# A change to a kernel

A Trainium2 kernel in raw Bass. Each change is traced through the code before it is run; then its result is given, and at the end why.

## The inputs

From the reference program:

~~~python
D_MODEL = 2048
BATCH = 1
SEQ = 256
DEPTH = 2
DEC_BATCH = 8
DEC_SEQ = 8
PAST_LEN = 2048
PAGE_SIZE = 128
N_MIXERS = 2
N_POOL_LAYERS = (DEPTH + 1) // 2
N_MLSTM_LAYERS = DEPTH // 2
POOL_WINDOWS = (2, 4, 8, 16)
N_POOL_GROUPS = len(POOL_WINDOWS)
POOL_GROUP_DIM = D_MODEL // N_POOL_GROUPS
POOL_BUF = max(POOL_WINDOWS) - 1
MLSTM_HEADS = 4
QK_DIM = D_MODEL // 2
V_DIM = D_MODEL
QK_HEAD_DIM = QK_DIM // MLSTM_HEADS
V_HEAD_DIM = V_DIM // MLSTM_HEADS
MLSTM_IN_DIM = 2 * QK_DIM + 2 * V_DIM + 2 * MLSTM_HEADS
CHUNK = 64
GATE_CAP = 15.0
D_FF = 4 * D_MODEL
EPS = 1e-6
kernel_name = "hybrid_pool_mlstm_decoder_step"
_drawn_inputs = setup_inputs
def setup_inputs(seed: int = 0) -> dict:
    key = jax.random.key(seed)
    ks = jax.random.split(key, 20)
    nrm = jax.random.normal
    f32 = jnp.float32
    b_i = 0.1 * nrm(ks[10], (N_MLSTM_LAYERS, MLSTM_HEADS), f32)
    b_f = jnp.linspace(3.0, 6.0, MLSTM_HEADS, dtype=f32)[None, :] + 0.1 * nrm(ks[11], (N_MLSTM_LAYERS, MLSTM_HEADS), f32)
    return {
        "x_prompt": nrm(ks[0], (BATCH, SEQ, D_MODEL), f32),
        "x_sample": nrm(ks[1], (DEC_BATCH, DEC_SEQ, D_MODEL), f32),
        "state_pool": nrm(ks[2], (N_POOL_LAYERS, DEC_BATCH, POOL_BUF, D_MODEL), f32),
        "state_mlstm_C": 0.05 * nrm(ks[3], (N_MLSTM_LAYERS, DEC_BATCH, MLSTM_HEADS, QK_HEAD_DIM, V_HEAD_DIM), f32),
        "state_mlstm_n": 0.1 * nrm(ks[4], (N_MLSTM_LAYERS, DEC_BATCH, MLSTM_HEADS, QK_HEAD_DIM), f32),
        "state_mlstm_m": nrm(ks[5], (N_MLSTM_LAYERS, DEC_BATCH, MLSTM_HEADS), f32),
        "norm_mix": 1.0 + 0.02 * nrm(ks[6], (DEPTH, D_MODEL), f32),
        "norm_ffn": 1.0 + 0.02 * nrm(ks[7], (DEPTH, D_MODEL), f32),
        "norm_final": 1.0 + 0.02 * nrm(ks[8], (D_MODEL,), f32),
        "pool_w": nrm(ks[9], (N_POOL_LAYERS, N_POOL_GROUPS, POOL_GROUP_DIM, POOL_GROUP_DIM), f32) * POOL_GROUP_DIM ** -0.5,
        "pool_scale": 1.0 + 0.02 * nrm(ks[12], (N_POOL_LAYERS, D_MODEL), f32),
        "mlstm_w_in": nrm(ks[13], (N_MLSTM_LAYERS, D_MODEL, MLSTM_IN_DIM), f32) * D_MODEL ** -0.5,
        "mlstm_b_gate": jnp.concatenate([b_i, b_f], axis=-1),
        "mlstm_head_norm": 1.0 + 0.02 * nrm(ks[14], (N_MLSTM_LAYERS, V_DIM), f32),
        "mlstm_w_out": nrm(ks[15], (N_MLSTM_LAYERS, V_DIM, D_MODEL), f32) * V_DIM ** -0.5,
        "ffn_w_up": nrm(ks[16], (DEPTH, D_MODEL, D_FF), f32) * D_MODEL ** -0.5,
        "ffn_w_down": nrm(ks[17], (DEPTH, D_FF, D_MODEL), f32) * D_FF ** -0.5,
    }
def setup_inputs(seed=0):
    import zlib
    import numpy as np
    out = dict(_drawn_inputs(seed))
    spreads = {}
    factors = {}
    for name, (base, spread) in spreads.items():
        noise = np.random.default_rng([zlib.crc32(name.encode()), seed]).standard_normal(out[name].shape)
        drawn = base * np.exp(spread * noise) if base else spread * noise
        out[name] = __import__('jax').numpy.asarray(drawn.astype(out[name].dtype))
    for name, factor in factors.items():
        out[name] = (out[name] * factor).astype(out[name].dtype)
    return out
~~~

## The kernel

This version passes the check below. Parts that the changes do not touch are left out, as marked.

~~~python
from contextlib import ExitStack
import numpy as np
import concourse.bass as bass
from concourse import mybir
F32 = mybir.dt.float32
F32R = mybir.dt.float32r
ACT = mybir.ActivationFunctionType
ALU = mybir.AluOpType
P = 128
D = 2048
KT = D // P
TP, NSEQ, TS = 256, 8, 8
# ... lines 13 to 21 left out
CH = KT // CK
# ... lines 23 to 31 left out
HEADS, DK, DV = 4, 256, 512
# ... lines 33 to 72 left out
def between(h, c):
# ... lines 74 to 77 left out
    pieces = [("turn", h + 1, t) for t in range(TT)] + [None, ("score", h + 1, 0)]
    return pieces[c - 2] if h + 1 < HEADS and c - 2 < len(pieces) else None
def fill_list():
    out = [("cols", 0, 0)] + [("turn", 0, t) for t in range(TT)] + [("score", 0, 0)]
    for h in range(HEADS):
        for b in range(NSEQ):
            out += [between(h, b)] if between(h, b) else []
            out.append(("upd", h, b))
    return out
FILL = {f: n + 1 for n, f in enumerate(fill_list())}
ACT_FILL = {f: n + 1 for n, f in enumerate([f for f in fill_list() if f[0] in ("turn", "updp")])}
DVE_FILL = {f: n + 1 for n, f in enumerate([f for f in fill_list() if f[0] not in ("turn", "updp")])}
# ... lines 90 to 111 left out
def build(nc, A, O):
    with ExitStack() as ctx:
        def sb(name, shape, dt=F32, where=ctx):
            return where.enter_context(nc.sbuf_tensor(name, shape, dt))
# ... lines 116 to 118 left out
        def sem(name):
            return ctx.enter_context(nc.semaphore(name))
# ... lines 121 to 125 left out
        one = sb("one", [P, 1])
# ... lines 127 to 160 left out
            with ExitStack() as r2:
                gw_raw = sb("gw_raw", [P, KT, 2 * HEADS], F32, r2)
                gw = sb("gw", [P, KT, 96 + HEADS], F32R, r2)
            with ExitStack() as r2:
                scan_p = [head_rows(f"scan_p{i}", [P + TP], r2) for i in range(2)]
                scan_s = [head_rows(f"scan_s{i}", [NSEQ, 4 + TS], r2) for i in range(2)]
                gates = head_rows("gates", [R_ALL], r2)
                pad_ = sb("pad_", [P, 1400 - R_ALL], F32, r2)
                grow = head_rows("grow", [T], r2)
                nbrow = head_rows("nbrow", [T], r2)
                mrow = head_rows("mrow", [T], r2)
                gz = head_rows("gz", [2, T], r2)
                gz_low = head_rows("gz_low", [2, T], r2)
            pad2 = sb("pad2", [P, 4608], F32, r)
            relu = sb("relu", [P, MT, T], F32, r)
            sq = sb("sq", [P, 2, T], F32, r)
            yrow = sb("yrow", [P, TT, D], F32, r)
        with ExitStack() as r:
            kvp = sb("kvp", [P, 2, DV + DK], F32, r)
            kvs = sb("kvs", [P, DV + DK], F32, r)
# ... lines 181 to 186 stand in the diff
            dec = sb("dec", [P, 2, BC - T - NS], F32, r)
            hs = sb("hs", [P, DV], F32, r)
            eb = hs[:, 0:448]
            qw = sb("qw", [P, 2, NS], F32, r)
            qs = sb("qs", [P, 2, NSEQ * GP + GP - TS], F32, r)
            qn = sb("qn", [P, 2, NS], F32, r)
            kw = sb("kw", [P, T], F32, r)
            rds = sb("rds", [P, NS], F32, r)
            dsum = sb("dsum", [P, P + NS], F32, r)
            nsum = sb("nsum", [P, 2, 1 + NSEQ], F32, r)
            cols = sb("cols", [P, 6, HEADS], F32, r)
        negm, EW, dec_row = gate_row[:, R_NEGM:R_E], gate_row[:, R_E:R_DEC], gate_row[:, R_DEC:R_WK]
        wk_row = gate_row[:, R_WK:R_ALL]
        rd, r2b, hss = rv, sqt, acc
        fin_gain = yT[:, 12:14, :].rearrange("p a t -> p (a t)")[:, 0:NC]
        s_half = yT[:, 14:16, :].rearrange("p a t -> p (a t)")[0:NS, 0:NC]
        s_pair = op_lo[:, :, 0:2 * NS]
        near = yT[:, 10, 0:MT * NSEQ * NEAR].rearrange("p (k r) -> p k r", r=NSEQ * NEAR)
        z_rows = yT[:, 11:16, :].rearrange("p a t -> p (a t)")[:, 0:TT * NC].rearrange("p (t n) -> p t n", n=NC)
# ... lines 206 to 209 left out
        X = [ctx.enter_context(nc.psum_tensor(f"X{i}", [P, 512], F32)) for i in range(4)]
# ... lines 211 to 245 left out
        pool_c = sem("pool_chain")
# ... lines 247 to 269 left out
        rows_in = sem("rows_in")
        eb_ok = sem("eb_ok")
        dec_ok = sem("dec_ok")
        filled = sem("filled")
        drained = sem("drained")
        drained_a = sem("drained_a")
        eb_exp = sem("eb_exp")
        prep_ok = sem("prep_ok")
        n_ok = sem("n_ok")
        x3_filled = sem("x3_filled")
        x3_read = sem("x3_read")
        qc_done = sem("qc_done")
        qs_ok = sem("qs_ok")
        att_s = sem("att_s")
        parts_set = sem("parts_set")
        hss_ok = sem("hss_ok")
        last_sq_ok = sem("last_sq_ok")
        ez_ok = sem("ez_ok")
        v3_hi_ok = sem("v3_hi_ok")
        v3_ok = sem("v3_ok")
# ... lines 290 to 295 stand in the diff
        r2_ok = sem("r2_ok")
        att_ok = sem("att_ok")
        att_hi_ok = sem("att_hi_ok")
        att_lo_ok = sem("att_lo_ok")
        y_ok = sem("y_ok")
        r_wide = sem("r_wide")
        fin_in = sem("fin_in")
        pair_ok = sem("pair_ok")
        sums_ok = sem("sums_ok")
        last_done = sem("last_done")
        half_ok = sem("half_ok")
        both_ok = sem("both_ok")
        sq_end = sem("sq_end")
        tail_inv = sem("tail_inv")
        tail_r = sem("tail_r")
        y_done = sem("y_done")
        w_up = [A["ffn_w_up"][i].rearrange("(c t p) n -> c p t n", t=CK, p=P) for i in range(2)]
        w_down = [A["ffn_w_down"][i].rearrange("(s c t p) n -> s c p t n", c=CH, t=CK, p=P) for i in range(2)]
        w_qkvo = A["mlstm_w_in"][0].rearrange("(c t p) n -> c p t n", t=CK, p=P)
        w_out = A["mlstm_w_out"][0].rearrange("(c t p) n -> c p t n", t=CK, p=P)
# ... lines 316 to 325 left out
        def half_of(h):
            return slice(NS * (h % 2), NS * (h % 2) + NS)
        def quarter_of(h, g, n):
            q = (2 * (h % 2) + g + n) % 4
            return slice(q * GP, (q + 1) * GP)
# ... lines 331 to 360 left out
        def _(sp):
# ... lines 362 to 365 left out
            def row_load(t):
                src = A["x_prompt"][0, t * P:(t + 1) * P, :] if t < 2 else A["sample_rows"]
                sp.dma_start(xrow[:, t, :], src).then_inc(x_in[t], 16)
# ... lines 369 to 382 left out
            def load(s, c, src):
                sp.wait_ge(w_lo_ok, chunk_no(s, c) - RING + 1)
                sp.dma_start(w_raw[:, c % RING], src).then_inc(w_in[c % RING], 16)
# ... lines 386 to 392 left out
            def state_store(h, b):
# ... lines 394 to 396 left out
                else:
                    sp.wait_ge(drained, DVE_FILL["upd", h, b])
# ... lines 399 to 474 left out
        def _(pool):
            n_chain = [0]
            def link(ins):
                n_chain[0] += 1
                ins.then_inc(pool_c, 1)
                pool.wait_ge(pool_c, n_chain[0])
# ... lines 481 to 489 left out
            def draw(g):
# ... lines 491 to 510 left out
                link(pool.tensor_tensor(own, own, ident[0:NS, 0:NS], ALU.subtract))
                two = band[:, g, 0:2 * BT].rearrange("p (a n) -> p a n", n=BT)[:, :, 0:P]
                pool.tensor_tensor(two, two, bc(ident[:, :], [P, 2, P]), ALU.subtract).then_inc(band_drawn, 1)
# ... lines 514 to 569 left out
            def hidden_tiles(first, s, k0):
                for m in range(MT):
# ... lines 572 to 577 left out
                    pool.tensor_tensor(lo, sq[:, m % 2:m % 2 + 1], hi.bitcast(F32), ALU.subtract).then_inc(a_lo_ok, 1)
# ... lines 579 to 586 left out
            for n, (hi, lo) in enumerate(GATE_COLS):
                pool.tensor_tensor(gw[:, :, lo:lo + HEADS], gw_raw[:, :, n * HEADS:(n + 1) * HEADS],
                                   gw[:, :, hi:hi + HEADS].bitcast(F32), ALU.subtract).then_inc(gw_lo_ok, 1)
# ... lines 590 to 612 left out
            link(pool.tensor_tensor(gates[:, R_E:R_WI], nbrow[:, :], mrow[:, :], ALU.subtract))
            link(pool.tensor_tensor(gates[:, R_WI:R_DEC].rearrange("h (b t) -> h b t", t=TS), m0b, seqs(mrow), ALU.subtract))
            link(pool.tensor_scalar(gates[:, R_DEC:R_DEC + 1], last_p, -1.0, None, ALU.mult))
            link(pool.tensor_tensor(gates[:, R_DEC + 1:R_DEC + 1 + NSEQ], m0[:, :], last_s, ALU.subtract))
            link(pool.tensor_tensor(gates[:, R_WK:R_WK + TP], grow[:, 0:TP], last_p.broadcast_to([HEADS, TP]), ALU.subtract))
            link(pool.tensor_tensor(seqs(gates, R_WK), seqs(grow),
                                    last_s.unsqueeze(2).broadcast_to([HEADS, NSEQ, TS]), ALU.subtract))
            link(pool.tensor_tensor(mnew[:, 0:1], last_p, nbrow[:, TP - 1:TP], ALU.subtract))
            link(pool.tensor_tensor(mnew[:, 1:], last_s, seqs(nbrow)[:, :, TS - 1], ALU.subtract))
            link(pool.memset(cols[:, :, :], 0.0))
            link(pool.memset(qs[:, :, :], 0.0))
            pool.memset(ST[:, 384:512], 0.0).then_inc(rows_ok, 1)
            with nc.allow_non_contiguous_dma("36 values"):
                pool.dma_start(O["m_prompt"][0].rearrange("b h -> h b"), mnew[:, 0:1]).then_inc(outs, 16)
                pool.dma_start(O["m_sample"][0].rearrange("b h -> h b"), mnew[:, 1:]).then_inc(outs, 16)
            def rows_of(h):
                if h:
                    pool.wait_ge(x3_read, X3_USES[f"den{h - 1}"])
                    pool.wait_ge(dec_ok, h)
                pool.dma_start(gate_row[:, :], head_gates[h:h + 1, :].broadcast_to([P, R_ALL])).then_inc(rows_in, 16)
            pool.wait_ge(gates_exp, 1)
            pool.dma_start(head_gates, gates[:, :]).then_inc(rows_out, 16)
            pool.wait_ge(rows_out, 16)
# ... lines 636 to 641 stand in the diff
                s4 = qkv[:, sq_block(h):sq_block(h) + 4, :]
                link(pool.tensor_tensor(s4, att(h), att(h), ALU.mult))
                link(pool.tensor_tensor(s4[:, 0:2], s4[:, 0:2], s4[:, 2:4], ALU.add))
                if h:
                    pool.wait_ge(x3_filled, X3_USES[f"ms{h - 1}"])
                pool.tensor_tensor(hss[:, :], s4[:, 0], s4[:, 1], ALU.add).then_inc(hss_ok, 1)
            def keys_sum(h):
                pool.wait_ge(rows_in, 16 * (h + 1))
                for t in range(2):
                    link(pool.tensor_tensor(kw[:, :], qkv[:, head_block(h) + 2 + t, :], wk_row, ALU.mult))
                    for n in (128, 64, 32, 16, 8):
                        link(pool.tensor_tensor(kw[:, TP - n:TP], kw[:, TP - n:TP], kw[:, TP - 2 * n:TP - n], ALU.add))
                    runs = kw[:, TP - TS:T].rearrange("p (b t) -> p b t", t=TS)
                    for n in (4, 2):
                        link(pool.tensor_tensor(runs[:, :, 0:n], runs[:, :, 0:n], runs[:, :, n:2 * n], ALU.add))
                    link(pool.tensor_tensor(nsum[:, t, :], runs[:, :, 0], runs[:, :, 1], ALU.add))
            def normaliser(h):
                pool.wait_ge(dec_ok, h + 1)
                pool.wait_ge(prep_ok, h + 1)
                link(pool.tensor_tensor(nT[:, h], nT[:, h], bc(dec[:, h % 2, 0:1 + NSEQ], [P, 2, 1 + NSEQ]), ALU.mult))
                pool.tensor_tensor(nT[:, h], nT[:, h], nsum[:, :, :], ALU.add).then_inc(n_ok, 1)
                pool.wait_ge(n_ok, h + 1)
            keys_sum(0)
            normaliser(0)
            for h in range(HEADS):
                if h + 1 < HEADS:
                    rows_of(h + 1)
                if h:
                    head_squares(h - 1)
# ... lines 671 to 676 stand in the diff
            pool.wait_ge(hss_ok, HEADS)
            squares(2, MT * GROUPS + MT * S_OUT)
            ffn(1, S_FFN1)
            squares(3, MT * GROUPS + MT * (S_END - MT), KT - MT)
        @block.scalar
        def _(act):
            shift = [0] * RING
            def split(s, c):
                if isinstance(s, int) and s == S_OUT:
                    shift[:] = RING_SHIFT
                act.wait_ge(w_in[c % RING], (s * (CH // RING) + 2 + c // RING + 1 + shift[c % RING]) * 16)
                if isinstance(s, int) and s == S_OUT and c == RING - 1:
                    act.wait_ge(gemm, used(S_QKV + 7, CH - 1))
                else:
                    act.wait_ge(gemm, used_before(s, c))
                act.activation(w_hi[:, c % RING], w_raw[:, c % RING], ACT.Copy).then_inc(w_hi_ok, 1)
            def split_o(a):
                if a >= CH * HEADS:
                    return split(S_OUT, a - CH * HEADS)
                act.wait_ge(w_in[o_slot(a)], 16 * o_loads(a))
                act.wait_ge(gemm, o_used(a))
                act.activation(w_hi[:, o_slot(a)], w_raw[:, o_slot(a)], ACT.Copy).then_inc(w_hi_ok, 1)
            def split_pool(n):
# ... lines 700 to 702 left out
                act.activation(w_hi[:, n % RING], w_raw[:, n % RING], ACT.Copy).then_inc(w_hi_ok, 1)
# ... lines 704 to 722 left out
            def root(j, dst, src):
                act.wait_ge(r_inv, 2 * j)
                act.activation(dst, src, ACT.Sqrt).then_inc(r_ok, 1)
# ... lines 726 to 737 left out
            def op_split(j, k, scale):
                act.activation(op_hi[:, k, :], hT[:, k, :], ACT.Copy, scale=scale).then_inc(op_hi_ok, 1)
            def d_hi(g, i):
# ... lines 741 to 743 left out
                ins = act.activation(a_hi[:, k, 0:TP], X[i][:, 0:TP], ACT.Copy, scale=vec(V_MIX + k))
                if i == 0:
                    ins = act.activation(a_hi[:, k:k + MT, TP:T], sample_part(X[0]), ACT.Copy)
                ins.then_inc(d_hi_ok, 1)
            def xs_split(k):
                act.activation(xs_hi[:, k, 0:T], hT[:, k, :], ACT.Copy, scale=vec(V_MIX + k)).then_inc(xs_hi_ok, 1)
            def z_out(t):
# ... lines 751 to 753 left out
                act.activation(z_rows[rows, t, :], G[rows, Z_BANK[t], :], ACT.Copy, scale=rcol[rows, t:t + 1]).then_inc(z_act, 1)
# ... lines 755 to 760 left out
            act.activation(xs_hi[:, :, T:], near, ACT.Copy).then_inc(xs_hi_ok, 1)
# ... lines 762 to 820 left out
            for j in range(MT):
                s = S_QKV - MT + j
                slab(s, norm_op(s, 1, V_MIX + KT))
                if j == 0:
                    act.wait_ge(small_in, 48)
                    act.wait_ge(gw_lo_ok, 1)
                    for n, (hi, lo) in enumerate(GATE_COLS):
                        act.activation(gw[:, :, hi:hi + HEADS], gw_raw[:, :, n * HEADS:(n + 1) * HEADS],
                                       ACT.Copy).then_inc(gw_hi_ok, 1)
# ... lines 830 to 845 left out
            def prep(h, i):
                p = h % 2
                if i < TT:
                    act.wait_ge(filled, FILL["turn", h, i])
                    act.wait_ge(drained, DVE_FILL["cols", 0, 0])
                    if h == 0 and i == 0:
                        act.wait_ge(rows_out, 16)
                    rows = slice(0, P) if i < 2 else half_of(h)
                    to = kvp[:, i] if i < 2 else kvs[rows]
                    act.activation(to[:, 0:DV], X[0][rows, :], ACT.Copy)
                    act.activation(to[:, DV:], X[1][rows, 0:DK], ACT.Copy, scale=cols[rows, 2 * i + 1, h:h + 1]).then_inc(drained_a, 1)
                elif i == TT:
                    act.wait_ge(rows_in, 16 * (h + 1))
                    act.activation(dec[:, p, :], dec_row, ACT.Copy).then_inc(dec_ok, 1)
                    if h:
                        act.wait_ge(prep_ok, h)
                    if h > 1:
                        act.wait_ge(x2_turned, h - 1)
                    act.activation(eb[:, P:TP], negm[:, P:TP], ACT.Exp, bias=cols[:, 0, h:h + 1]).then_inc(eb_exp, 1)
                    act.wait_ge(eb_ok, h + 1)
                    diagonal = eb[:, 0:384].rearrange("p (a n) -> p a n", n=P)[:, 0:3:2, :]
                    act.activation(diagonal, diagonal, ACT.Exp).then_inc(eb_exp, 1)
                    act.activation(eb[half_of(h), 384:448], eb[half_of(h), 384:448], ACT.Exp).then_inc(eb_exp, 1)
            slab(S_QKV + 7, None, {i + 1: (lambda i=i: prep(0, i)) for i in range(TT + 1)})
            def root2(h):
                act.wait_ge(r2_inv, h + 1)
                act.activation(r2b[:, :], r2b[:, :], ACT.Sqrt).then_inc(r2_ok, 1)
            def group_hi(h, g):
                act.wait_ge(drained_a, ACT_FILL["turn", h, 2])
                act.wait_ge(parts_set, 1)
                if h:
                    act.wait_ge(filled, FILL["upd", h - 1, 4 * g + 3])
                src = quarter_of(h, g, 0)
                act.activation(v3[src, g, :], kvs[src, 0:DV], ACT.Copy).then_inc(v3_hi_ok, 1)
# ... lines 880 to 885 stand in the diff
                    act.wait_ge(filled, FILL["upd", h, b - 2])
                elif h:
                    act.wait_ge(filled, FILL["upd", h - 1, NSEQ - 2 + b])
                act.wait_ge(k3_ok, 2 * h + g + 1)
                act.activation(kwb[:, b % 2, :], k3[:, g, :].bitcast(F32), ACT.Copy,
                               scale=parts[:, (2 * h + g) % 4, b % 4:b % 4 + 1]).then_inc(kwb_ok, 1)
            def samples_kept(h):
                act.wait_ge(qc_done, NSEQ // 2 * (h + 1))
                if h + 1 < HEADS:
                    act.wait_ge(drained, DVE_FILL["score", h + 1, 0])
                act.activation(hs[:, :], X[2][:, :], ACT.Copy).then_inc(hs_kept, 1)
            def gate(h):
                act.wait_ge(evicted, tiles_out(S_O + h, MT - 1))
                z4 = qkv[:, z_block(h):z_block(h) + 4, :]
                act.activation(z4, z4, ACT.Sigmoid).then_inc(ez_ok, 1)
            def att_hi(k):
# ... lines 902 to 907 stand in the diff
                    samples_kept(h - 1)
                for c in range(CH):
                    split_o(CH * h + c + A_LEAD)
                    if c + 1 < NSEQ:
                        key(h, c + 1)
                    elif h + 1 < HEADS:
                        key(h + 1, 0)
                    if c == 1:
# ... lines 916 to 921 stand in the diff
                        act.wait_ge(filled, FILL["updp", h, 0])
                        n = ITEM[h, "prompt"]
                        if n >= C_SLOTS:
                            act.wait_ge(c_out[c_slot(h, "prompt")], 16 * (c_stores(h, "prompt") - 1))
                        act.activation(c_at[c_slot(h, "prompt")][:, 0], X[0][:, :], ACT.Copy)
                        act.activation(c_at[c_slot(h, "prompt")][:, 1], X[1][:, :], ACT.Copy).then_inc(drained_a, 1)
                    elif h + 1 < HEADS and 1 < c < TT + 4:
                        prep(h + 1, c - 2)
                    if h and c == 4:
                        root2(h - 1)
                    if h == HEADS - 1 and c >= 6:
                        act.wait_ge(hss_ok, h)
                        act.wait_ge(att_ok, h)
                        if c == CH - 1:
                            samples_kept(HEADS - 1)
                        for k in range(2 * (c - 6), 2 * (c - 5)):
                            att_hi(k)
            gate(HEADS - 1)
            def early():
                act.wait_ge(att_s, HEADS)
# ... lines 942 to 955 left out
            def sample_pairs():
                act.wait_ge(gemm, tile_done(S_END - MT - 1, MT - 1))
                for n, part in enumerate((a_hi, a_lo)):
                    act.activation(s_pair[:, :, n * NS:(n + 1) * NS], part[:, :, TP:T].bitcast(F32), ACT.Copy).then_inc(pair_ok, 1)
# ... lines 960 to 964 left out
            for n, t in enumerate(LAST_TILES):
                rows, r = slice(0, ROWS[t]), rcol[0:ROWS[t], t:t + 1]
                act.wait_ge(last_done, n + 1)
                if t == 2:
                    act.activation(s_half, G[NS:P, t, :], ACT.Copy).then_inc(half_ok, 1)
# ... lines 970 to 975 left out
        def _(v):
            n_chain = [0]
            def link(ins):
                n_chain[0] += 1
                ins.then_inc(dve, 1)
                v.wait_ge(dve, n_chain[0])
            def lo_of(slot):
                v.tensor_tensor(w_lo[:, slot], w_raw[:, slot], w_hi[:, slot].bitcast(F32), ALU.subtract).then_inc(w_lo_ok, 1)
# ... lines 984 to 1013 left out
            def inverse(j, dst, src, n):
                v.tensor_scalar(dst, src, 1.0 / n, EPS, ALU.mult, ALU.add).then_inc(r_inv, 1)
# ... lines 1016 to 1037 left out
            def xs_split(k):
                v.wait_ge(xs_hi_ok, (1, 2, 4, 5)[k])
                v.scalar_tensor_tensor(out=xs_lo[:, k, 0:T], in0=hT[:, k, :], scalar=vec(V_MIX + k),
                                       in1=xs_hi[:, k, 0:T].bitcast(F32), op0=ALU.mult, op1=ALU.subtract).then_inc(xs_lo_ok, 1)
            def d_lo(g, i):
                k, n = MT * g + i, MT * (g - 1) + TURN.index(i)
                v.wait_ge(d_hi_ok, n + 1)
                ins = v.scalar_tensor_tensor(out=a_lo[:, k, 0:TP], in0=X[i][:, 0:TP], scalar=vec(V_MIX + k),
                                             in1=a_hi[:, k, 0:TP].bitcast(F32), op0=ALU.mult, op1=ALU.subtract)
                if i == 0:
                    ins = v.tensor_tensor(a_lo[:, k:k + MT, TP:T], sample_part(X[0]), a_hi[:, k:k + MT, TP:T].bitcast(F32),
                                          ALU.subtract)
                ins.then_inc(d_lo_ok, 1)
            def op_split(j, k, col):
                v.wait_ge(op_hi_ok, KT * j + k + 1)
                v.scalar_tensor_tensor(out=op_lo[:, k, :], in0=hT[:, k, :], scalar=vec(col + k),
                                       in1=op_hi[:, k, :].bitcast(F32), op0=ALU.mult, op1=ALU.subtract).then_inc(op_lo_ok, 1)
# ... lines 1055 to 1060 left out
            v.tensor_tensor(xs_lo[:, :, T:], near, xs_hi[:, :, T:].bitcast(F32), ALU.subtract).then_inc(xs_lo_ok, 1)
# ... lines 1062 to 1212 left out
            def token_gates():
                v.wait_ge(filled, FILL["cols", 0, 0])
                v.tensor_copy(cols[:, :, :], X[0][:, 0:24].rearrange("p (a h) -> p a h", h=HEADS)).then_inc(drained, 1)
                v.wait_ge(drained, DVE_FILL["cols", 0, 0])
            def prep(h, i):
                p = h % 2
                if i == TT:
# ... lines 1220 to 1226 left out
                    v.scalar_tensor_tensor(out=eb[half_of(h), 384:448], in0=negm[half_of(h), TP:T], scalar=cols[half_of(h), 4, h:h + 1],
                                           in1=causal_s[half_of(h), :], op0=ALU.add, op1=ALU.add).then_inc(eb_ok, 1)
                elif i == TT + 1:
                    v.wait_ge(filled, FILL["score", h, 0])
                    v.wait_ge(eb_exp, 3 * h + 3)
                    v.scalar_tensor_tensor(out=ST[:, 0:384], in0=X[0][:, 0:384], scalar=QSCALE, in1=eb[:, 0:384],
                                           op0=ALU.mult, op1=ALU.mult)
                    for n in range(2):
                        ins = v.scalar_tensor_tensor(out=in_quarters(ST[half_of(h), 384:512])[:, n],
                                                     in0=by_quarter(X[0][half_of(h), 384:448])[:, n], scalar=QSCALE,
                                                     in1=by_quarter(eb[half_of(h), 384:448])[:, n], op0=ALU.mult, op1=ALU.mult)
                    ins.then_inc(drained, 1)
# ... lines 1239 to 1243 left out
                    v.wait_ge(drained, DVE_FILL["score", h, 0])
# ... lines 1245 to 1250 left out
                    v.tensor_tensor(dsum[:, 0:P], ST[:, P:TP], ST[:, TP:384], ALU.add)
                    link(v.tensor_tensor(dsum[:, P:], qn[:, 0, :], qn[:, 1, :], ALU.add))
                    for n in range(2):
                        part = by_quarter(dsum[half_of(h), P:])[:, n]
                        ins = v.tensor_tensor(part, part, in_quarters(ST[half_of(h), 384:512])[:, n], ALU.add)
# ... lines 1256 to 1258 left out
            def mean_square(h):
                v.wait_ge(x3_filled, X3_USES[f"ms{h}"])
                v.tensor_scalar(r2b[:, :], X[3][:, 0:T], 1.0 / DV, EPS, ALU.mult, ALU.add).then_inc(x3_read, 1)
                v.wait_ge(x3_read, X3_USES[f"ms{h}"])
                v.reciprocal(r2b[:, :], r2b[:, :]).then_inc(r2_inv, 1)
            def scaled(h):
                v.wait_ge(r2_ok, h + 1)
                link(v.tensor_tensor(att(h), att(h), bc(r2b[:, :], [P, 4, T]), ALU.mult))
            def gated(h):
                v.wait_ge(ez_ok, h + 1)
                z4 = qkv[:, z_block(h):z_block(h) + 4, :]
                v.tensor_tensor(att(h), att(h), z4, ALU.mult).then_inc(att_ok, 1)
            def a_lo_of(k):
                v.wait_ge(att_hi_ok, k + 1)
                v.scalar_tensor_tensor(out=a_lo[:, k, :], in0=qkv[:, KT + k, :], scalar=vec(V_HEAD + k),
                                       in1=a_hi[:, k, :].bitcast(F32), op0=ALU.mult, op1=ALU.subtract).then_inc(att_lo_ok, 1)
            def samples_out(h):
                v.wait_ge(x2_turned, h + 1)
                v.tensor_tensor(att(h)[:, :, TP:T], X[2][:, 0:4 * NS].rearrange("p (a t) -> p a t", t=NS),
                                bc(rds[:, :], [P, 4, NS]), ALU.mult).then_inc(att_s, 1)
            def group_lo(h, g):
                src = quarter_of(h, g, 0)
                v.wait_ge(v3_hi_ok, 2 * (2 * h + g + 1))
                v.tensor_tensor(v3[quarter_of(h, g, 1), g, :], kvs[src, 0:DV], v3[src, g, :].bitcast(F32),
                                ALU.subtract).then_inc(v3_ok, 1)
# ... lines 1284 to 1289 stand in the diff
                link(v.scalar_tensor_tensor(out=rd[:, :], in0=X[3][:, 0:T], scalar=-1.0, in1=EW[:, 0:T],
                                            op0=ALU.mult, op1=ALU.max))
                v.tensor_tensor(rd[:, :], X[3][:, 0:T], rd[:, :], ALU.max).then_inc(x3_read, 1)
                v.wait_ge(x3_read, X3_USES[f"den{h}"])
            def num_out(h):
                v.wait_ge(filled, FILL["num", h, 0])
                for i in range(2):
                    ins = v.tensor_tensor(att(h)[:, 2 * i:2 * i + 2, 0:TP], X[i][:, :].rearrange("p (a t) -> p a t", t=TP),
# ... lines 1298 to 1303 stand in the diff
                p = h % 2
                if h:
                    v.wait_ge(qc_done, NSEQ // 2 * h)
                slots = qs[:, :, 0:NSEQ * GP].rearrange("p t (b c) -> p t b c", c=GP)[:, :, :, GP - TS:]
                for t in range(2):
                    ins = v.tensor_copy(slots[:, t], qw[:, t, :].rearrange("p (b t) -> p b t", t=TS))
                ins.then_inc(qs_ok, 1)
                for c in range(CH):
                    if c == 0:
                        if h:
                            samples_out(h - 1)
                            v.wait_ge(att_s, h)
                        link(v.tensor_copy(rds[:, :], rd[:, TP:T]))
                        num_out(h)
                    split_o(CH * h + c + A_LEAD)
                    if h + 1 < HEADS and 1 < c < TT + 4:
                        prep(h + 1, c - 2)
                    if c == 2:
                        group_lo(h, 1)
                    if c == 6 and h + 1 < HEADS:
                        group_lo(h + 1, 0)
                    if h and c == 3:
                        mean_square(h - 1)
                    if c == CH - 1:
                        for m in range(MT):
                            v.wait_ge(gemm, tile_done(S_O + h, m))
                            v.tensor_tensor(qkv[:, z_block(h) + m, :], G[:, m, 0:T], Rb[:, :], ALU.mult).then_inc(evicted, 1)
                    v.wait_ge(filled, FILL["upd", h, c])
                    for t in range(2):
                        st = c_at[c_slot(h, c)][:, t]
                        ins = v.scalar_tensor_tensor(out=st, in0=st, scalar=dec[:, p, 1 + c:2 + c],
                                                     in1=X[t][:, :], op0=ALU.mult, op1=ALU.add)
                    ins.then_inc(drained, 1)
                    if h and c == 4:
                        scaled(h - 1)
                    if h and c == 5:
                        gated(h - 1)
                    if h == HEADS - 1 and c >= 6:
                        for k in range(2 * (c - 6), 2 * (c - 5)):
                            a_lo_of(k)
# ... lines 1344 to 1349 stand in the diff
                v.wait_ge(last_sq_ok, 1)
                link(v.tensor_tensor(s4[:, 0:2], s4[:, 0:2], s4[:, 2:4], ALU.add))
                v.wait_ge(x3_filled, X3_USES["ms2"])
                v.tensor_tensor(hss[:, :], s4[:, 0], s4[:, 1], ALU.add).then_inc(hss_ok, 1)
                for k in range(4, 12):
                    a_lo_of(k)
            def last_head_gated():
                scaled(HEADS - 1)
                gated(HEADS - 1)
            def last_head_lo():
                for k in range(12, KT):
                    a_lo_of(k)
            for j in range(MT):
                s = S_OUT + j
                slab(s, add_norm(s, 2, V_FFN + KT),
                     {"early": early, 1: lambda: mean_square(HEADS - 1), 2: last_head_gated, 3: last_head_lo} if j == 0 else None)
            for i in range(C_SLOTS):
                v.wait_ge(c_out[i], 16 * len(ITEMS) // C_SLOTS)
            v.wait_ge(outs, 16 * 3)
            ffn(1, S_FFN1, 3)
# ... lines 1370 to 1403 left out
        def _(pe):
# ... lines 1405 to 1459 left out
            def prompt(g, i, t):
                at, b = ((slice(0, BT), B0), (slice(P, TP), B1))[t]
                return pe.matmul(X[i][:, at], xrow[:, t, features(g, i)], band[:, g, b:b + at.stop - at.start], start=t == 0,
                                 stop=t == 1, skip_group_check=True)
            def pooled_prompt(m):
                w = slice(m * P, (m + 1) * P)
                pe.matmul(G[:, m, 0:BT], z_rows[:, 0, w], band[:, 0, B0:B0 + BT], start=True, stop=False, skip_group_check=True)
                pe.matmul(G[:, m, P:TP], z_rows[:, 1, w], band[:, 0, B1:B1 + P], start=False, stop=True, skip_group_check=True)
            def pooled_samples(m):
                rows = slice(0, NS + NSEQ * NEAR)
                pe.matmul(G[:, m, TP:T], z_rows[rows, 2, m * P:(m + 1) * P], band[rows, 0, BS:BP], start=False, stop=True,
                          skip_group_check=True).then_inc(gemm, 1)
            def samples(g):
                rows = NS + NSEQ * NEAR
                for i in range(MT):
                    at = slice(TP + i * NS, TP + (i + 1) * NS)
                    ins = pe.matmul(X[0][:, at], xrow[0:rows, 2, features(g, i)], band[0:rows, g, BS:BP], start=False,
                                    stop=g < GROUPS - 1, skip_group_check=True)
                    if g == GROUPS - 1:
                        ins = pe.matmul(X[0][:, at], far[0:NS, i * P:(i + 1) * P], band[0:NS, g, BP:BP + NS], start=False,
                                        stop=True, skip_group_check=True)
# ... lines 1481 to 1556 left out
            def bank_free(f):
                done = order[:order.index(f)]
                by_dve, by_act = ([e for e in done if e in by] for by in (DVE_FILL, ACT_FILL))
                if by_dve:
                    pe.wait_ge(drained, DVE_FILL[by_dve[-1]])
                if by_act:
                    pe.wait_ge(drained_a, ACT_FILL[by_act[-1]])
            def token_gates():
# ... lines 1565 to 1567 left out
                for t in range(TT):
                    for n, row in enumerate((grow[:, tok(t)], gates[:, R_WK + t * P:R_WK + t * P + ROWS[t]])):
                        at = 4 * (2 * t + n)
                        for r in range(0, P, ROWS[t]):
                            ins = pe.matmul(X[0][r:r + ROWS[t], at:at + HEADS], row, eye, start=at == 0, stop=True,
                                            skip_group_check=True)
                ins.then_inc(filled, 1)
# ... lines 1575 to 1580 left out
            def prep(h, i):
# ... lines 1582 to 1589 left out
                else:
                    bank_free(("score", h, 0))
                    first = True
                    for rows, a, b, at in ((slice(0, P), 0, TP, 0), (slice(0, P), P, TP, TP), (half_of(h), TP, T, 384)):
                        for t in range(2):
                            ins = pe.matmul(X[0][rows, at:at + b - a], qkv[:, q + 2 + t, a:a + rows.stop - rows.start],
                                            qkv[:, q + t, a:b], start=first, stop=t == 1, skip_group_check=True)
                            first = False
                ins.then_inc(filled, 1)
# ... lines 1599 to 1604 left out
            def samples_turned(h):
                pe.wait_ge(hs_kept, h + 1)
                for n in range(4):
                    ins = pe.matmul(X[2][:, n * NS:(n + 1) * NS], hs[:, n * P:(n + 1) * P], fold[:, :], start=True, stop=True,
                                    skip_group_check=True)
                ins.then_inc(x2_turned, 1)
            def den(h):
# ... lines 1612 to 1614 left out
                pe.matmul(X[3][:, 0:P], ones, ST[:, 0:P], start=True, stop=False, skip_group_check=True)
                pe.matmul(X[3][:, P:T], ones, dsum[:, :], start=False, stop=True, skip_group_check=True).then_inc(x3_filled, 1)
            def num(h):
                bank_free(("num", h, 0))
                for n in range(4):
                    w = slice(n * P, (n + 1) * P)
                    at = (n % 2) * TP
                    pe.matmul(X[n // 2][:, at:at + TP], kvp[:, 0, w], ST[:, 0:TP], start=n % 2 == 0, stop=False,
                              skip_group_check=True)
                    ins = pe.matmul(X[n // 2][:, at + P:at + TP], kvp[:, 1, w], ST[:, TP:384], start=False, stop=True,
                                    skip_group_check=True)
                ins.then_inc(filled, 1)
            def prompt_state(h):
                bank_free(("updp", h, 0))
                for t in range(2):
                    for i in range(2):
                        ins = pe.matmul(X[t][:, :], kvp[:, i, DV + t * P:DV + (t + 1) * P], kvp[:, i, 0:DV],
                                        start=i == 0, stop=i == 1)
                ins.then_inc(filled, 1)
# ... lines 1634 to 1636 left out
                        samples_turned(h - 1)
                    num(h)
                elif c == 1:
                    prompt_state(h)
                elif between(h, c):
                    prep(h + 1, c - 2)
                elif c == CH - 1 and h + 1 < HEADS:
                    den(h + 1)
            den(0)
            for h in range(HEADS):
                p = h % 2
                for c in range(CH):
                    s = S_O + h
                    pe.wait_ge(w_lo_ok, chunk_no(s, c) + 1)
                    free = (lambda m: pe.wait_ge(evicted, tiles_out(s - 1, m))) if c == 0 else None
                    chunk(o_slot(CH * h + c), op_hi, op_lo, CK * c, c == 0, c == CH - 1, free, None, lambda: halfway(h, c),
                          MT - 1 if 1 < c < CH - 1 else MT // 2)
                    if h and c == 2:
                        head_norm_sum(h - 1)
                    if c == 0:
# ... lines 1657 to 1664 stand in the diff
                            pe.wait_ge(c_in[c_slot(h, b)], 16 * c_loads(h, b))
                        for b in (c, c + 1):
                            for t in range(2):
                                quarter = 2 * (b % 2) + t
                                ins = pe.matmul(X[2][quarter * GP:(quarter + 1) * GP, :], query(b, t),
                                                c_at[c_slot(h, b)][:, t, :], start=False, stop=c == CH - 2, skip_group_check=True)
                        ins.then_inc(qc_done, 1)
                    bank_free(("upd", h, c))
                    pe.wait_ge(v3_ok, 2 * h + c // 4 + 1)
                    pe.wait_ge(kwb_ok, NSEQ * h + c + 1)
                    for t in range(2):
                        ins = pe.matmul(X[t][:, :], kwb[:, c % 2, t * P:(t + 1) * P], v3[:, c // 4, :], start=True, stop=True)
                    ins.then_inc(filled, 1)
            samples_turned(HEADS - 1)
            slab(S_OUT, a_hi, a_lo, lambda k: pe.wait_ge(att_lo_ok, k + 1),
                 lambda c: head_norm_sum(HEADS - 1) if c == 1 else None)
            with pe.Fori(1, MT) as j:
                slab(S_OUT + j, a_hi, a_lo)
            ffn(1, S_FFN1, 2)
            def token_sums(x, first, last):
                for t in range(TT):
                    ins = pe.matmul(X[3][0:ROWS[t], t:t + 1], x[:, tok(t)], one[:, 0:1], start=first and t == 0, stop=last,
                                    skip_group_check=True)
# ... lines 1688 to 1692 left out
            def tokens(t, c, end=False):
                for i in range(CK):
                    k, at = CK * c + i, c % RING
                    first, last = c == 0 and i == 0, end and i == CK - 1
                    if t == 2:
                        pe.matmul(G[:, t, :], s_pair[:, k, :], w_hi[:, at, i, :], start=first, stop=False,
                                  skip_group_check=True)
                        ins = pe.matmul(G[:, t, :], s_pair[:, k, :], w_lo[:, at, i, :], start=False, stop=last,
                                        skip_group_check=True)
                    else:
                        pe.matmul(G[:, t, :], a_hi[:, k, tok(t)], w_hi[:, at, i, :], start=first, stop=False,
                                  skip_group_check=True)
                        pe.matmul(G[:, t, :], a_lo[:, k, tok(t)], w_hi[:, at, i, :], start=False, stop=False,
                                  skip_group_check=True)
                        ins = pe.matmul(G[:, t, :], a_hi[:, k, tok(t)], w_lo[:, at, i, :], start=False, stop=last,
                                        skip_group_check=True)
                return ins
            for c in range(CH - RING):
# ... lines 1711 to 1718 left out
                if c == 2:
                    for t in range(TT):
                        for m in range(MT):
                            pe.matmul(G[0:ROWS[t], t, m * P:(m + 1) * P], hT[:, KT - MT + m, tok(t)], ident[:, :],
                                      start=False, stop=False, skip_group_check=True)
# ... lines 1724 to 1742 left out
_OUTS = [("y_first", (P, FT * T)), ("y_last", (T, NC)), ("pool_prompt", (1, 1, PAD, D)),
         ("pool_old", (NSEQ, PAD - TS, D)), ("pool_new", (NS, D)), ("C_prompt", (1, 1, HEADS, DK, DV)), ("n_cols", (P, HEADS * 2 * (1 + NSEQ))),
         ("m_prompt", (1, 1, HEADS)), ("C_sample", (1, NSEQ, HEADS, DK, DV)), ("m_sample", (1, NSEQ, HEADS))]
# ... lines 1746 to 1748 left out
    for at, n in ((0, P), (P, P), (TP, NS)):
# ... lines 1750 to 1782 left out
~~~

## The check

Each version is built for the chip and then run in the instruction-level simulator with its race detector on. The run must end, and the outputs must be finite and agree with the reference within bounds. A version can fail by a data race, a semaphore race, a deadlock, NaN or inf, wrong values, a read of memory that it has not written, or a refusal by the build. The simulator fills memory that was never written with NaN and refuses most reads of bytes that still belong to an earlier tile.

## Change 1, to the kernel above

~~~diff
--- before.py
+++ after.py
@@ -181,6 +181,7 @@
             v3 = sb("v3", [P, 2, DV], F32R, r)
             k3 = sb("k3", [P, 2, DK], F32R, r)
             kwb = sb("kwb", [P, 2, DK], F32R, r)
+            s3 = sb("s3", [P, 2, P], F32R, r)
             cst = sb("cst", [P, C_SLOTS - 1, 2, DV], F32, r)
             ST = sb("ST", [P, 512], F32, r)
             gate_row = sb("gate_row", [P, R_ALL], F32, r)
@@ -290,6 +291,9 @@
         k3_hi_ok = sem("k3_hi_ok")
         k3_ok = sem("k3_ok")
         kwb_ok = sem("kwb_ok")
+        s3_hi_ok = sem("s3_hi_ok")
+        s3_ok = sem("s3_ok")
+        s3_clear = sem("s3_clear")
         hs_kept = sem("hs_kept")
         x2_turned = sem("x2_turned")
         r2_inv = sem("r2_inv")
@@ -636,6 +640,7 @@
             rows_of(0)
             pool.wait_ge(filled, FILL["cols", 0, 0])
             link(pool.memset(v3[:, :, :].bitcast(F32), 0.0))
+            link(pool.memset(s3[:, :, :].bitcast(F32), 0.0))
             pool.memset(k3[:, :, :].bitcast(F32), 0.0).then_inc(parts_set, 1)
             def head_squares(h):
                 pool.wait_ge(att_s, h + 1)
@@ -671,6 +676,9 @@
                 if h + 1 < HEADS:
                     keys_sum(h + 1)
                     normaliser(h + 1)
+                    pool.wait_ge(filled, FILL["upd", h, 4])
+                    for g in range(2):
+                        pool.memset(s3[quarter_of(h + 1, g, 3), g, :].bitcast(F32), 0.0).then_inc(s3_clear, 1)
             pool.dma_start(O["n_cols"], nT[:, :, :, :].rearrange("p h t b -> p (h t b)")).then_inc(outs, 16)
             pool.wait_ge(x3_filled, X3_USES["ms3"])
             pool.wait_ge(att_ok, HEADS)
@@ -880,6 +888,14 @@
                 act.activation(v3[quarter_of(h, g, 2), g, :], kvs[src, 0:DV], ACT.Copy).then_inc(v3_hi_ok, 1)
                 act.activation(k3[src, g, :], kvs[src, DV:], ACT.Copy).then_inc(k3_hi_ok, 1)
                 act.activation(k3[quarter_of(h, g, 1), g, :], kvs[src, DV:], ACT.Copy).then_inc(k3_hi_ok, 1)
+            def scores_hi(h):
+                act.wait_ge(drained, DVE_FILL["score", h, 0])
+                if h:
+                    act.wait_ge(filled, FILL["upd", h - 1, 4])
+                for g in range(2):
+                    src = quarter_of(h, g, 0)
+                    for n in range(2):
+                        act.activation(s3[quarter_of(h, g, n), g, :], ST[src, 384:512], ACT.Copy).then_inc(s3_hi_ok, 1)
             def key(h, b):
                 g = b // 4
                 if b > 1:
@@ -902,6 +918,7 @@
                 act.wait_ge(att_ok, k // 4 + 1)
                 act.activation(a_hi[:, k, :], qkv[:, KT + k, :], ACT.Copy, scale=vec(V_HEAD + k)).then_inc(att_hi_ok, 1)
             group_hi(0, 0)
+            scores_hi(0)
             key(0, 0)
             for h in range(HEADS):
                 if h:
@@ -916,6 +933,8 @@
                         group_hi(h, 1)
                     if c == 6 and h + 1 < HEADS:
                         group_hi(h + 1, 0)
+                    if c == CH - 1 and h + 1 < HEADS:
+                        scores_hi(h + 1)
                     if h and c == 0:
                         gate(h - 1)
                     if c == 1:
@@ -1284,6 +1303,14 @@
                 v.wait_ge(k3_hi_ok, 2 * (2 * h + g + 1))
                 v.tensor_tensor(k3[quarter_of(h, g, 2), g, :], kvs[src, DV:], k3[src, g, :].bitcast(F32),
                                 ALU.subtract).then_inc(k3_ok, 1)
+            def scores_lo(h):
+                if h:
+                    v.wait_ge(filled, FILL["upd", h - 1, 4])
+                for g in range(2):
+                    v.wait_ge(s3_hi_ok, 4 * h + 2 * g + 2)
+                    src = quarter_of(h, g, 0)
+                    v.tensor_tensor(s3[quarter_of(h, g, 2), g, :], ST[src, 384:512], s3[src, g, :].bitcast(F32),
+                                    ALU.subtract).then_inc(s3_ok, 1)
             def den_kept(h):
                 v.wait_ge(x3_filled, X3_USES[f"den{h}"])
                 v.wait_ge(rows_in, 16 * (h + 1))
@@ -1298,6 +1325,7 @@
                                           bc(rd[:, 0:TP], [P, 2, TP]), ALU.mult)
                 ins.then_inc(drained, 1)
             group_lo(0, 0)
+            scores_lo(0)
             den_kept(0)
             link(v.reciprocal(rd[:, :], rd[:, :]))
             for h in range(HEADS):
@@ -1344,6 +1372,7 @@
                 if h + 1 < HEADS:
                     den_kept(h + 1)
                     link(v.reciprocal(rd[:, :], rd[:, :]))
+                    scores_lo(h + 1)
             samples_out(HEADS - 1)
             def early():
                 s4 = qkv[:, sq_block(HEADS - 1):sq_block(HEADS - 1) + 4, :]
@@ -1657,8 +1686,14 @@
                         pe.wait_ge(drained_a, ACT_FILL["turn", h, 2])
                         if h:
                             pe.wait_ge(att_s, h)
-                        pe.matmul(X[2][:, :], ST[half_of(h), 384:512], kvs[half_of(h), 0:DV], start=True, stop=False,
-                                  skip_group_check=True)
+                        pe.wait_ge(v3_ok, 2 * h + 1)
+                        pe.wait_ge(s3_ok, 2 * h + 2)
+                        if h:
+                            pe.wait_ge(s3_clear, 2 * h)
+                        pe.matmul(X[2][:, :], s3[:, 0, :], v3[:, 0, :], start=True, stop=False, skip_group_check=True)
+                    if c == 4:
+                        pe.wait_ge(v3_ok, 2 * h + 2)
+                        pe.matmul(X[2][:, :], s3[:, 1, :], v3[:, 1, :], start=False, stop=False, skip_group_check=True)
                     if c % 2 == 0:
                         pe.wait_ge(qs_ok, h + 1)
                         for b in (c, c + 1):
~~~

### Trace

1. Hunks in order.
- New SBUF tensor `s3` [128, 2, 128] float32r in scope `r`.
- New semaphores `s3_hi_ok`, `s3_ok`, `s3_clear`.
- Pool zeroes all of `s3`, linked, before the `k3` memset that raises `parts_set`.
- Pool, per head: waits `filled` ≥ `FILL["upd", h, 4]`, zeroes quarter 3 of `s3` for g = 0, 1, each raising `s3_clear`.
- ACT `scores_hi(h)`: four copies from `ST[src, 384:512]` into `s3` quarters 0, 1; called after `group_hi(0, 0)` and at `c == CH - 1`.
- DVE `scores_lo(h)`: two subtracts into quarter 2; called after `group_lo(0, 0)` and at the end of each head.
- PE: one matmul into `X[2]` becomes two, at c = 0 and c = 4, on `s3` and `v3`.

2. Space. `s3` adds 2·128·4 = 1024 bytes per partition and shifts the tensors after it. The regions overlay each other, and the lines that fix the sizes are left out, so the total cannot be formed. Three more semaphores are small against the 256 on the core, of which some are reserved.

3. Layout. NS = 64 from `eb[half_of(h), 384:448]`; GP = 32, as four quarters fill `X[2]`. Head 0, g = 0: src = partitions 0–31; quarters n = 0..3 hold `v3` = (hi, lo, hi, 0) and `s3` = (hi, hi, lo, 0). The sum is hi·hi + hi·lo + lo·hi, as intended. g = 1: src = 32–63, inside `half_of(0)`. Head 1: q = 2 and 3, partitions 64–127, inside `half_of(1)`. Does quarter 3 hold stale data? For head 1, g = 0 it is q = 1, where head 0 left hi in `s3` and lo in `v3`; the new memset zeroes the `s3` side, so the product vanishes. Unwritten columns of `ST[:, 384:512]` are zero from the earlier pool memset.

4. Operand legality. Both SBUF inputs of the subtract start at `src`, the same quadrant; only the output moves. Every slice is 32 partitions from a multiple of 32. Both matmul operands are float32r, K = 128, M = 128, N = 512, one bank. The memsets go through an fp32 view on Pool, in SBUF. All legal.

5. Accumulation. c = 0 has `start=True` over all 128 partitions and 512 columns; the c = 4 matmul adds with `start=False`. `samples_turned` writes `X[2]` with `start=True` only in the halfway hook of c = 0, before that first matmul. The bits stay set.

6. First use of `s3`. `scores_hi(0)` follows `group_hi(0, 0)`, which holds `act.wait_ge(parts_set, 1)`; the `s3` memset is linked before the raiser of `parts_set`. Ordered. The wait on `drained` ≥ `DVE_FILL["score", 0, 0]` covers the `ST` read. DVE `prep(0, TT + 1)` comes before `group_lo(0, 0)`, since `den(0)` needs its `dsum`; no cycle. `scores_lo(0)` waits 2, then 4.

7. Counts. `s3_hi_ok` reaches 4h + 4 per head: h = 1 waits 6, 8; h = 3 waits 14, 16. `s3_ok` waits 2, 4, 6, 8 match two increments per head. `s3_clear` gets two increments for h = 0, 1, 2; PE waits 2, 4, 6. `v3_ok`: head 0 g = 0 gives 1, g = 1 gives 2 at DVE c = 2, so PE waits 1 and 2, head 3 waits 7 and 8. All reachable.

8. Overwriting `s3` while PE reads it. The last read for head h is the c = 4 matmul, issued before the matmuls of `("upd", h, 4)`. The Trainium skill, TensorE: Matmul & The Clock Gate, states that matmuls start and finish in program order, so `filled` ≥ `FILL["upd", h, 4]` implies that read is done. Pool, ACT and DVE each carry that wait. The three writers touch disjoint quarters for each g. Closed. For `v3`: `group_hi(h, g)` waits `FILL["upd", h - 1, 4 * g + 3]`, entries 3 and 7, which follow the reads at c = 0 and c = 4.

9. Overwriting `ST` while ACT and DVE read it. DVE writes the scores of head h + 1 at c = TT + 3 = 6 of head h (TT = 3). `scores_lo(h)` sits earlier on DVE's queue; PE waits `s3_ok` ≥ 2h + 2 at c = 0, and the DVE write waits `filled` ≥ `FILL["score", h + 1, 0]`, a later PE instruction. `s3_ok` itself follows `s3_hi_ok` = 4h + 4, and ScalarE's queue is strict FIFO, by the Trainium skill, PSUM — Partial Sum Buffer. Both readers precede the write. For `scores_lo`'s own read of `ST`, `v.wait_ge(drained, DVE_FILL["score", h, 0])` precedes it in `prep`.

10. Semaphore ambiguity. Can the next head's increments meet an earlier wait? `s3_clear` 3 and 4 need `("upd", 1, 4)`, after PE's wait for 2 at head 1, c = 0. `s3_hi_ok` 5 needs `("upd", 0, 4)`, which needs `s3_ok` ≥ 2, after DVE's wait for 4. Each semaphore has one raising engine. The first wait for 2 runs beside increments 3 and 4, which come in order from ACT and name the same prefix.

11. Deadlock on ACT. `scores_hi(h + 1)` at c = 7 waits on the DVE score drain at DVE c = 6, which needs `eb_exp` from ACT's `prep` at c = 5 and PE's halfway hook at c = 6. `key(h + 1, 0)` and `split_o` for c = 7 come earlier on ACT. Nothing DVE needs before c = 6 sits behind the call.

12. Deadlock on DVE. `scores_lo(h + 1)` needs ACT past c = 7. `key(h + 1, 0)` needs `k3_ok` from `group_lo(h + 1, 0)` at DVE c = 6 and `("upd", h, 6)`; both come before the end of DVE's head. `split_o` there waits on `gemm` for a slot used by an earlier chunk; `o_used` and `A_LEAD` are left out. PE's new `s3_ok` wait sits after chunk 0 of head h + 1, whose `free` waits and `num` need DVE's evictions and `drained` of c = 7, all earlier on DVE.

13. Deadlock on Pool. The new wait on `("upd", h, 4)` delays `rows_of(h + 2)` and `head_squares(h)`. PE's `head_norm_sum(h - 1)` at c = 2 needs `head_squares(h - 1)`, issued before the wait in the same trip. `normaliser(h + 1)` before it needs `prep_ok` from DVE c = 6, so the wait is already met. The memsets then precede `rows_of(h + 2)`, which PE does not need before c = 0 of head h + 1. No cycle.

14. Pool neighbours. The two memsets write different bytes, and the later `keys_sum` touches other tensors. The removed matmul took no wait away; `drained_a` and `att_s` stay.

15. Weighing. No printed line shows a race, a cycle or a wrong sum. The riskiest new access is the rewrite of `s3` by three engines against the c = 4 matmul, closed by the waits on `FILL["upd", h, 4]`. The open risk is the extra 1 KiB of SBUF and its shift of the overlay. The forecast is a pass.

Verdict before the run: it passes the check (chance of passing: 70 in 100).

### Result

The version failed with a data race.

~~~text
RaceCondition: Serialization hazard (Pool instruction with Q7 core 0 writing SBUF partitions 32-47 then Pool instruction with Q7 core 2 writing SBUF partitions 32-47): the earlier instruction is Pool instruction #387 and engine Pool is only synchronized with Pool instructions through #386 when the current instruction issues; two Q7 cores both reading, or both writing, the same 16 SBUF partitions at the same time can corrupt data and hang the Pool engine (seen on trn2 hardware). Make the Pool engine wait for the earlier instruction's completion before it issues the current one.
Earlier instruction:
I-1517 :  PL Memset wait:S[filled]>=15 out=[dt.float32@s3_set+8192:[[256, 32], [1, 128]]] mode=Const constant=0  update:S[s3_clear]++1
Current instruction:
I-1523 :  PL TensorTensor wait:S[att_s]>=1 out=[dt.float32@qkv_set+1280:[[10240, 128], [1, 1280]]] in=[dt.float32@qkv_set+5120:[[10240, 128], [1, 1280]], dt.float32@qkv_set+5120:[[10240, 128], [1, 1280]]] op=AluOpType.mult  update:S[pool_chain]++1
~~~

## Trying a fix

The message says Pool instruction #387, the memset raising `s3_clear`, may still run when the multiply `att(h) * att(h)` of `head_squares` issues; Pool is synchronized only through #386. For h = 0, g = 0, `quarter_of(1, 0, 3)` gives q = (2 + 0 + 3) % 4 = 1, so the memset starts at partition 32. Cores count from there: core 0 has 32-47. The multiply starts at partition 0, so core 2 has 32-47. Different bytes do not help, and the memsets' `then_inc(s3_clear, 1)` has no Pool wait. A repair must hold Pool until both memsets finish. A wait for 2h + 2 after the g loop does so in all three trips and keeps PE's counts. The pair itself never shares partitions.

~~~diff
--- before.py
+++ after.py
@@ -680,4 +680,5 @@
                     for g in range(2):
                         pool.memset(s3[quarter_of(h + 1, g, 3), g, :].bitcast(F32), 0.0).then_inc(s3_clear, 1)
+                    pool.wait_ge(s3_clear, 2 * (h + 1))
             pool.dma_start(O["n_cols"], nT[:, :, :, :].rearrange("p h t b -> p (h t b)")).then_inc(outs, 16)
             pool.wait_ge(x3_filled, X3_USES["ms3"])
~~~

The waits ask for 2, 4 and 6, exactly what the memsets of trips 0, 1 and 2 have raised, so both are complete before the next Pool instruction. `normaliser` already waits on `n_ok` before them. Pool waits only on its own issued work, so no cycle arises, and no space is added. The remaining risk is a fault in later heads that the first stop hid, such as the rewrite of `s3`; its printed waits look sufficient. A pass is likely. Chance of passing: 86 in 100.

The patched version passed the check.

The pass confirms that holding Pool after the memset pair removes the reported race; the check found no later fault behind it. The patched version was not run on a chip. The patch cures the fault and keeps the whole change. Pool now enters the next trip only after both memsets end. "A repair must hold Pool until both memsets finish" is too wide for trip h = 1: its g = 1 memset starts at partition 0, so its cores are counted as those of `head_squares` are. It is also not the only repair: moving the memsets off Pool would remove the pair as well.

## Why change 1 failed

The rule comes from the message: two Q7 cores must not both read, or both write, the same 16 partitions at once, whatever the tensor. The Trainium skill, GPSIMD Engine Reference, agrees that consecutive Pool instructions are no barrier between cores. Before the change, `keys_sum` was linked and `normaliser` ended with `pool.wait_ge(n_ok, h + 1)`, so neither left a Pool compute instruction running ahead of `head_squares`.

The trace in hindsight. Step 14 stood at the fault and closed it wrongly: "The two memsets write different bytes, and the later `keys_sum` touches other tensors." It assumed that disjoint bytes make neighbouring Pool instructions safe. It also named the wrong neighbour: after the memsets of trip h = 0 come `rows_of(2)` and then `head_squares(0)`, before any `keys_sum`.

The printed code showed the gap. Most of the surrounding Pool compute is wrapped in `link` or, like `normaliser`, ends in a wait on its own semaphore; the exceptions printed nearby, such as the `k3` memset and the last add of `head_squares`, cover all 128 partitions. The new memsets had neither protection. Step 4 called them legal without asking which cores serve them. Step 15 therefore ranked PE's read of `s3` and the extra 1 KiB as the risks, and its claim that no printed line shows a race is false. Step 5 is wrong in its "only": `samples_turned(HEADS - 1)` also writes `X[2]` after the head loop, but that comes after the last of these sums, so its conclusion stands. The counts of step 7 hold.

To carry over. When a change adds a Pool compute instruction, compare its start partition with those of the Pool compute instructions before and after it. Where the starts differ and two different cores would both read, or both write, the same 16 partitions, the earlier instruction must be known to Pool as complete before the later one issues, even if the tensors differ. A semaphore awaited only by another engine does not by itself give that order.
